# A change to a kernel

A Trainium2 kernel in Tile for eight cores. Each change is traced through the code before it is run; then its result is given, and at the end why.

## The inputs

From the reference program:

~~~python
D_MODEL = 1024
BATCH = 1
SEQ = 1024
DEPTH = 1
GRID_W = 64
MIX_WIDTH = D_MODEL
NA_HEADS = 8
NA_HEAD_DIM = 64
NA_WIDTH = NA_HEADS * NA_HEAD_DIM
NA_WIN_R = 8
NA_WIN_C = 16
NA_QCB = 16
NA_KCB = 32
NA_NCB = GRID_W // NA_QCB
HG_HEADS = 4
HG_DK = 128
HG_DV = 128
HG_FDIM = HG_HEADS * HG_DK
HG_WIDTH = HG_HEADS * HG_DV
HG_CHUNK = 64
D_FF = 4 * D_MODEL
RMS_EPS = 1e-6
SPLIT_SIZES = (NA_WIDTH, NA_WIDTH, NA_WIDTH, HG_FDIM, HG_FDIM, HG_FDIM, HG_WIDTH, HG_WIDTH)
D_IN_PROJ = 3 * NA_WIDTH + 3 * HG_FDIM + 2 * HG_WIDTH
kernel_name = "hybrid_natten_hgrn2_encoder_block"
_drawn_inputs = setup_float32
def setup_float32(seed: int = 0) -> dict:
    key = jax.random.key(0)
    ks = jax.random.split(key, 14)
    f32 = jnp.float32
    nrm = lambda k, shape, s: jax.random.normal(k, shape, f32) * s
    return {
        "x": jax.random.normal(ks[0], (BATCH, SEQ, D_MODEL), f32),
        "w_in": nrm(ks[1], (DEPTH, D_MODEL, D_IN_PROJ), D_MODEL ** -0.5),
        "w_out": nrm(ks[2], (DEPTH, MIX_WIDTH, D_MODEL), MIX_WIDTH ** -0.5),
        "attn_norm_w": 1.0 + nrm(ks[3], (DEPTH, D_MODEL), 0.02),
        "mlp_norm_w": 1.0 + nrm(ks[4], (DEPTH, D_MODEL), 0.02),
        "q_norm_w": 1.0 + nrm(ks[5], (DEPTH, NA_HEAD_DIM), 0.02),
        "k_norm_w": 1.0 + nrm(ks[6], (DEPTH, NA_HEAD_DIM), 0.02),
        "rpb": nrm(ks[7], (DEPTH, NA_HEADS, 2 * NA_WIN_R - 1, 2 * NA_WIN_C - 1), 0.02),
        "hg_norm_w": 1.0 + nrm(ks[8], (DEPTH, HG_DV), 0.02),
        "lb_fwd": 1.0 + nrm(ks[9], (DEPTH + 1, HG_FDIM), 0.1),
        "lb_bwd": 1.0 + nrm(ks[10], (DEPTH + 1, HG_FDIM), 0.1),
        "w_up": nrm(ks[11], (DEPTH, D_MODEL, D_FF), D_MODEL ** -0.5),
        "w_down": nrm(ks[12], (DEPTH, D_FF, D_MODEL), D_FF ** -0.5),
    }
def setup_float32(seed=0):
    import zlib
    import numpy as np
    out = dict(_drawn_inputs(seed))
    spreads = {}
    factors = {'attn_norm_w': 3.204,
     'mlp_norm_w': 10.432,
     'q_norm_w': 8.0,
     'k_norm_w': 8.0,
     'rpb': 64.0,
     'hg_norm_w': 6.439}
    for name, (base, spread) in spreads.items():
        noise = np.random.default_rng([zlib.crc32(name.encode()), seed]).standard_normal(out[name].shape)
        drawn = base * np.exp(spread * noise) if base else spread * noise
        out[name] = __import__('jax').numpy.asarray(drawn.astype(out[name].dtype))
    for name, factor in factors.items():
        out[name] = (out[name] * factor).astype(out[name].dtype)
    return out
def setup_inputs():
    return {k: jnp.asarray(v).astype(jnp.bfloat16) for k, v in setup_float32(0).items()}
~~~

## The kernel

This version passes the check below. Lines that stand in the diff are not repeated here, as marked.

~~~python
import numpy as np
import concourse.bass as bass
from concourse import mybir
F32 = mybir.dt.float32
BF = mybir.dt.bfloat16
U8 = mybir.dt.uint8
ALU = mybir.AluOpType
ACT = mybir.ActivationFunctionType
AX = mybir.AxisListType
NEG = -1.0e9
def input_shard_spec():
    return {}
def _bf16(a):
    import ml_dtypes
    return np.ascontiguousarray(a).astype(ml_dtypes.bfloat16)
def _tables():
    full = np.zeros((2, 128, 896), np.float32)
    inter = np.zeros((2, 128, 640), np.float32)
    for o in range(2):
        for qr in range(2):
            for qc in range(64):
                qcol = 63 - qc if o else qc
                st = min(max(qcol - 8, 0), 48)
                for kc in range(64):
                    kcol = 63 - kc if o else kc
                    bad = not (st <= kcol < st + 16)
                    for j in range(14):
                        if bad:
                            full[o, qr * 64 + qc, j * 64 + kc] = NEG
                    for j in range(10):
                        dr = j - 4 - qr
                        ok = (-4 <= dr <= 3) if o == 0 else (-3 <= dr <= 4)
                        if bad or not ok:
                            inter[o, qr * 64 + qc, j * 64 + kc] = NEG
    eye = np.eye(128, dtype=np.float32)
    perm = np.stack([eye, eye[::-1]])
    return full, inter, perm
def _level_masks():
    m = np.zeros((6, 128, 32), np.uint8)
    for p in range(128):
        j = p % 32
        m[0, p, j] = 1
        for n, s in enumerate((1, 2, 4, 8, 16)):
            for i in range(32):
                if i // (2 * s) == j // (2 * s) and i // s == j // s + 1:
                    m[n + 1, p, i] = 1
    return np.ascontiguousarray(m.transpose(1, 0, 2))
def kernel(tc, ins, outs):
    nc = tc.nc
    V, S, G, T = nc.vector, nc.scalar, nc.gpsimd, nc.tensor
# ... lines 51 to 143 stand in the diff
        deps = ([bulk[-2]] if len(bulk) > 1 else []) + ([after] if after is not None else [])
# ... lines 145 to 188 stand in the diff
        if flip[0] % 2:
# ... lines 190 to 221 stand in the diff
    V.tensor_copy(out=rp2[:], in_=pr1[:])
    pr2 = pa(F32, [15, 31])
# ... lines 224 to 249 stand in the diff
    fch = [ph.tile([128, 512], F32, name=f"fch{i}") for i in range(2)]
    ktok = ph.tile([128, 8, 128], BF, name="ktok")
    def hg_levels(hf):
        q, k = qt[hf], kt[hf]
        V.memset(adg[hf][:], 0.0)
        pd = pw([128, 6, 128])
        pf = pa()
        def small(n, qq):
            for c in range(4):
                for r in range(4):
                    lo = c * 128 + r * 32
                    T.matmul(
                        pd[r * 32 : r * 32 + 32, n, c * 32 : c * 32 + 32],
                        k[:, lo : lo + 32],
                        qq[:, lo : lo + 32],
                        start=True,
                        stop=True,
                        tile_position=(0, r * 32),
                    )
            V.copy_predicated(
                out=adg[hf][:],
                mask=lvl[:, n, :].unsqueeze(1).broadcast_to([128, 4, 32]),
                data=pd[:, n, :].rearrange("p (c i) -> p c i", i=32),
            )
        small(0, q0[hf])
        fcur = f1[hf][:]
        foff = 0
        for n, s in enumerate((1, 2, 4, 8, 16, 32, 64)):
            if s <= 16:
                small(n + 1, q)
            elif s == 32:
                for c in range(4):
                    for r in (0, 64):
                        lo = c * 128 + r
                        T.matmul(pf[r : r + 32, lo + 32 : lo + 64], k[:, lo : lo + 32], q[:, lo + 32 : lo + 64], start=True, stop=True, tile_position=(0, r))
            else:
                for c in range(4):
                    lo = c * 128
                    T.matmul(pf[0:64, lo + 64 : lo + 128], k[:, lo : lo + 64], q[:, lo + 64 : lo + 128], start=True, stop=True, tile_position=(0, 0))
            nb = 512 // (2 * s)
            fv = fcur.rearrange("p (n t) -> p n t", t=2)
            qv = q[:].rearrange("p (n t s) -> p n t s", t=2, s=s)
            kv = k[:].rearrange("p (n t s) -> p n t s", t=2, s=s)
            V.tensor_tensor(out=qv[:, :, 1, :], in0=qv[:, :, 1, :], in1=fv[:, :, 0].unsqueeze(2).broadcast_to([128, nb, s]), op=ALU.mult)
            G.tensor_tensor(out=kv[:, :, 0, :], in0=kv[:, :, 0, :], in1=fv[:, :, 1].unsqueeze(2).broadcast_to([128, nb, s]), op=ALU.mult)
            nxt = fch[hf][:, foff : foff + nb]
            G.tensor_tensor(out=nxt, in0=fv[:, :, 0], in1=fv[:, :, 1], op=ALU.mult)
            fcur = nxt
            foff += nb
        pfv = pf[:].rearrange("p (c i) -> p c i", i=128)
        cs = slice(hf * 4, hf * 4 + 4)
        S.copy(out=a_sb[0:64, cs, 64:128], in_=pfv[0:64, :, 64:128])
        S.copy(out=a_sb[0:32, cs, 32:64], in_=pfv[0:32, :, 32:64])
        S.copy(out=a_sb[64:96, cs, 96:128], in_=pfv[64:96, :, 96:128])
        for r in range(4):
# ... lines 305 to 317 stand in the diff
        n = 4 if hf == 0 else 3
        for c in range(n):
            cc = hf * 4 + c
            T.matmul(pu[:, c * 128 : (c + 1) * 128], ktok[:, cc, :], hv[:, cc, :], start=True, stop=True)
        for c in range(n):
            cc = hf * 4 + c
            src = pu[:, c * 128 : (c + 1) * 128]
            if cc == 0:
                V.tensor_copy(out=sst[:, 1, :], in_=src)
            else:
                V.scalar_tensor_tensor(out=sst[:, cc + 1, :], in0=sst[:, cc, :], scalar=f128[hf][:, c : c + 1], in1=src, op0=ALU.mult, op1=ALU.add)
        po = pa()
        for c in range(4):
            cc = hf * 4 + c
            o = po[:, c * 128 : (c + 1) * 128]
            T.matmul(o, a_sb[:, cc, :], hv[:, cc, :], start=True, stop=cc == 0)
            if cc:
                T.matmul(o, qt[hf][:, c * 128 : (c + 1) * 128], sst[:, cc, :], start=False, stop=True)
        for c in range(4):
# ... lines 337 to 404 stand in the diff
    for k in range(8):
        T.matmul(pg[:], xoT[:, k, :], w_g[:, k, :], start=k == 0, stop=k == 7)
    tg = ph.tile([128, 512], F32, tag="junk", name="tg", bufs=2)
    S.activation(out=tg[:], in_=pg[:], func=ACT.Tanh, scale=0.5)
    V.tensor_scalar(out=tg[:], in0=tg[:], scalar1=0.5, scalar2=0.5, op0=ALU.mult, op1=ALU.add)
    V.tensor_tensor(out=sg[:], in0=pg[:], in1=tg[:], op=ALU.mult)
    for k in range(4, 8):
        G.tensor_scalar(out=w_out[:, k, :], in0=w_out[:, k, :], scalar1=prmT[:, 14:15], scalar2=1.0, op0=ALU.mult, op1=ALU.mult)
    with tc.collective(replica_groups=groups, shared_outs=[recv[:]], sems=1) as cc:
        inc = cc.remote_dma_broadcast_einops(recv[:], snd[:], remote_sem=cc.sems[0], rearrange="R P S F -> S P R F")
        arrived = cc.wait_inc(cc.sems[0], inc, acquire=[recv[:]])
    for j in range(N_EARLY, 16):
        load_up(j, arrived if j == N_EARLY else None)
    es1.close()
    mp = es.enter_context(tc.sbuf_pool(name="mlp", bufs=1))
    w_dn = mp.tile([128, 32, 1024], BF, name="w_dn")
    wdn_d = ins["w_down"][0].rearrange("(k p) c -> p k c", p=128)
    for j in range(16):
        bulk_dma(w_dn[:, j * 2 : (j + 1) * 2, :], wdn_d[:, j * 2 : (j + 1) * 2, :])
# ... lines 424 to 436 stand in the diff
    ors = mp.tile([128, 4], F32, name="ors")
    V.reduce_sum(out=oss[:], in_=osq[:].rearrange("p (h v) -> p h v", v=128), axis=AX.X)
    rstd(ors[:], oss[:], 128, 4)
    yh = mp.tile([128, 512], BF, name="yh")
    for h in range(4):
        hs = slice(h * 128, (h + 1) * 128)
# ... lines 443 to 469 stand in the diff
    V.reciprocal(out=r2[:], in_=r2[:])
    aT = mp.tile([128, 32, 128], BF, name="aT")
    for j in range(8):
        pu = pa()
        for b in range(4):
            for k in range(8):
                T.matmul(pu[:, b * 128 : (b + 1) * 128], w_up[:, k, j * 512 + b * 128 : j * 512 + (b + 1) * 128], hwT[:, k, :], start=k == 0, stop=k == 7)
        rl = mp.tile([128, 512], BF, tag="rl", name="rl", bufs=3)
        S.activation(out=rl[:], in_=pu[:], func=ACT.Relu)
        V.tensor_tensor(out=aT[:, j * 4 : j * 4 + 4, :].rearrange("p k t -> p (k t)"), in0=rl[:], in1=rl[:], op=ALU.mult)
    NP = 4
# ... lines 481 to 496 stand in the diff
        for a0, hb, src in ((1, 15, gv[64:128, :, 0, :]), (0, 14, gv[0:64, :, 1, :])):
            dst = bass.AP(out.tensor if hasattr(out, "tensor") else out, hb * 65536 + n * cw, [[1024, 64], [-131072, 4], [1, cw]])
            SP.dma_start(out=dst, in_=src)
    es.close()
~~~

## The check

Each version is built for the chip and then run in the instruction-level simulator with its race detector on. The run must end, and the outputs must be finite and agree with the reference within bounds. A version can fail by a data race, a semaphore race, a deadlock, NaN or inf, wrong values, a read of memory that it has not written, or a refusal by the build. The simulator fills memory that was never written with NaN and refuses most reads of bytes that still belong to an earlier tile. Tile gives a tile its slot at its first write; tiles of one tag take their slots in the order in which the code first writes them, while other ready work may be reordered; a deadlock over slots is found when the kernel is built.

## Change 1, to the kernel above

~~~diff
--- before.py
+++ after.py
@@ -51,93 +51,94 @@
     x = ins["x"]
     out = outs[0]
     groups = [list(range(8))]
-    pid = nc.sync.snap(nc.sync.partition_id())
-    odd = nc.sync.snap(pid % 2)
-    hgh = nc.sync.snap(pid // 2)
+    SP = nc.sync
+    pid = SP.snap(SP.partition_id())
+    odd = SP.snap(pid % 2)
+    hgh = SP.snap(pid // 2)
+    apid = S.snap(S.partition_id())
+    aodd = S.snap(apid % 2)
+    ahgh = S.snap(apid // 2)
     full_np, inter_np, perm_np = _tables()
-    mask_d = nc.inline_tensor(_bf16(np.concatenate([full_np, inter_np], axis=2)[:, ::-1]), "mask_tab")
-    perm_d = nc.inline_tensor(_bf16(perm_np), "perm_tab")
+    tabs_np = -np.concatenate([full_np, inter_np], axis=2)
+    perms_np = np.concatenate([perm_np, np.stack([np.eye(128, dtype=np.float32)] * 2), np.stack([np.eye(128, dtype=np.float32)[::-1]] * 2)], axis=2)
+    perms_np = np.concatenate([perms_np, np.zeros((2, 128, 1), np.float32)], axis=2)
+    perms_np[1, :, 384] = 1.0
+    mask_d = nc.inline_tensor(_bf16(tabs_np), "mask_tab")
+    perm_d = nc.inline_tensor(_bf16(perms_np), "perm_tab")
     lvl_d = nc.inline_tensor(_level_masks(), "lvl_tab")
-    odd_np = np.zeros((2, 128, 1), np.float32)
-    odd_np[1] = 1.0
-    odd_d = nc.inline_tensor(odd_np, "odd_tab")
     rpb_pad = nc.dram_tensor("rpb_pad", [15, 128], BF)
     from contextlib import ExitStack
     es = ExitStack()
     wpool = es.enter_context(tc.sbuf_pool(name="wts", bufs=1))
     psum = es.enter_context(tc.psum_pool(name="psum", bufs=1))
-    def pa(dt=F32, shape=None, bufs=4):
+    def pa(dt=F32, shape=None):
         n = 512 if dt == F32 else 1024
-        return psum.tile(shape or [128, n], dt, tag="pa", name="pa", bufs=bufs)
+        return psum.tile(shape or [128, n], dt, tag="pa", name="pa", bufs=4)
     def pw(shape):
         return psum.tile(shape, F32, tag="pw", name="pw", bufs=2)
-    ident = wpool.tile([128, 128], BF, name="ident")
-    anti = wpool.tile([128, 128], BF, name="anti")
+    perms = wpool.tile([128, 385], BF, name="perms")
+    perm, ident, anti = perms[:, 0:128], perms[:, 128:256], perms[:, 256:384]
     w_out = wpool.tile([128, 8, 1024], BF, name="w_out")
     w_up = wpool.tile([128, 8, 4096], BF, name="w_up")
     x_own = wpool.tile([128, 1024], BF, name="x_own")
     sg = wpool.tile([128, 512], F32, name="sg")
-    mlpw = wpool.tile([128, 1024], BF, name="mlpw")
     recv = wpool.tile([128, 8, 192], BF, name="recv")
     prmT = wpool.tile([128, 24], F32, name="prmT")
     mhalf = wpool.tile([128, 16], F32, name="mhalf")
+    eps = wpool.tile([128, 1], F32, name="eps")
     es1 = ExitStack()
     ph = es1.enter_context(tc.sbuf_pool(name="ph1", bufs=1))
     xs = [ph.tile([128, 1024], BF, name=f"xs{m}") for m in range(8)]
     xT = ph.tile([128, 8, 1024], BF, name="xT")
-    perm = ph.tile([128, 128], BF, name="perm")
     w_t = ph.tile([128, 8, 320], BF, name="w_t")
     w_q = ph.tile([128, 8, 128], BF, name="w_q")
     w_f = ph.tile([128, 8, 128], BF, name="w_f")
     w_g = ph.tile([128, 8, 512], BF, name="w_g")
     prm = ph.tile([24, 128], BF, name="prm")
-    oddt = ph.tile([128, 1], F32, name="oddt")
     masks = ph.tile([128, 1536], BF, name="masks")
     tab = ph.tile([128, 1536], BF, name="tab")
     lvl = ph.tile([128, 6, 32], U8, name="lvl")
-    SP = nc.sync
+    rp = ph.tile([15, 31], BF, name="rp")
+    pm15 = ph.tile([15, 15], BF, name="pm15")
+    pm31 = ph.tile([31, 31], BF, name="pm31")
     wi = ins["w_in"][0].rearrange("(k p) c -> p k c", p=128)
+    S.preload_act_table(ACT.Sqrt)
+    V.memset(prm[:], 0.0)
+    V.memset(eps[:], 1e-6)
     V.memset(mhalf[:], -0.5)
-    V.memset(prm[:], 0.0)
-    id24 = ph.tile([24, 24], BF, name="id24")
-    SP.dma_start(out=id24[:], in_=perm_d[0, 0:24, 0:24])
-    SP.dma_start(out=perm[:], in_=perm_d[bass.ds(odd, 1), :, :].rearrange("o p c -> (o p) c"))
-    for m in range(4):
+    wz = ph.tile([128, 1024], BF, tag="xo", name="wz")
+    V.memset(wz[:, 0:640], 0.0)
+    def load_x(m):
         off = SP.snap(odd * ((7 - 2 * m) * 128) + m * 128)
         SP.dma_start(out=xs[m][:], in_=x[0, bass.ds(off, 128), :])
-    rp = ph.tile([15, 31], BF, name="rp")
-    SP.dma_start(out=rp[:], in_=ins["rpb"][0, bass.ds(pid, 1), :, :].rearrange("o r c -> (o r) c"))
-    pm15 = ph.tile([15, 15], BF, name="pm15")
-    pm31 = ph.tile([31, 31], BF, name="pm31")
-    o15 = SP.snap(odd * 113)
-    o31 = SP.snap(odd * 97)
-    SP.dma_start(out=pm15[:], in_=perm_d[bass.ds(odd, 1), 0:15, bass.ds(o15, 15)].rearrange("o p c -> (o p) c"))
-    SP.dma_start(out=pm31[:], in_=perm_d[bass.ds(odd, 1), 0:31, bass.ds(o31, 31)].rearrange("o p c -> (o p) c"))
-    SP.dma_start(out=ident[:], in_=perm_d[0, :, :])
-    SP.dma_start(out=anti[:], in_=perm_d[1, :, :])
-    SP.dma_start(out=prm[0:8, :], in_=ins["attn_norm_w"][0].rearrange("(k p) -> k p", p=128))
-    SP.dma_start(out=prm[8:10, :], in_=ins["lb_fwd"][:, bass.ds(SP.snap(hgh * 128), 128)])
-    SP.dma_start(out=prm[10:12, :], in_=ins["lb_bwd"][:, bass.ds(SP.snap(hgh * 128), 128)])
-    SP.dma_start(out=prm[12:13, 0:64], in_=ins["q_norm_w"][:, :])
-    SP.dma_start(out=prm[13:14, 0:64], in_=ins["k_norm_w"][:, :])
-    SP.dma_start(out=prm[14:15, :], in_=ins["hg_norm_w"][:, :])
-    SP.dma_start(out=oddt[:], in_=odd_d[bass.ds(odd, 1), :, :].rearrange("o p c -> (o p) c"))
+    def one(ap):
+        return ap.rearrange("o p c -> (o p) c")
+    S.dma_start(out=perms[:], in_=one(perm_d[bass.ds(aodd, 1), :, :]))
+    S.dma_start(out=prm[0:8, :], in_=ins["attn_norm_w"][0].rearrange("(k p) -> k p", p=128))
+    S.dma_start(out=prm[8:10, :], in_=ins["lb_fwd"][:, bass.ds(S.snap(ahgh * 128), 128)])
+    S.dma_start(out=prm[10:12, :], in_=ins["lb_bwd"][:, bass.ds(S.snap(ahgh * 128), 128)])
+    S.dma_start(out=prm[12:13, 0:64], in_=ins["q_norm_w"][:, :])
+    S.dma_start(out=prm[13:14, 0:64], in_=ins["k_norm_w"][:, :])
+    S.dma_start(out=prm[14:15, :], in_=ins["hg_norm_w"][:, :])
+    S.dma_start(out=prm[16:24, :], in_=ins["mlp_norm_w"][0].rearrange("(k p) -> k p", p=128))
+    S.dma_start(out=rp[:], in_=one(ins["rpb"][0, bass.ds(apid, 1), :, :]))
+    S.dma_start(out=pm15[:], in_=one(perm_d[bass.ds(aodd, 1), 0:15, bass.ds(S.snap(aodd * 113), 15)]))
+    S.dma_start(out=pm31[:], in_=one(perm_d[bass.ds(aodd, 1), 0:31, bass.ds(S.snap(aodd * 97), 31)]))
+    for m in range(4):
+        load_x(m)
     SP.dma_start(out=w_f[:], in_=wi[:, :, bass.ds(SP.snap(hgh * 128 + 2048 + odd * 512), 128)])
     SP.dma_start(out=w_q[:], in_=wi[:, :, bass.ds(SP.snap(hgh * 128 + 1536), 128)])
     for m in range(4, 8):
-        off = SP.snap(odd * ((7 - 2 * m) * 128) + m * 128)
-        SP.dma_start(out=xs[m][:], in_=x[0, bass.ds(off, 128), :])
+        load_x(m)
     for g in range(2):
         SP.dma_start(out=w_t[:, :, g * 64 : g * 64 + 64], in_=wi[:, :, bass.ds(SP.snap(pid * 64 + g * 512), 64)])
     SP.dma_start(out=w_t[:, :, 128:256], in_=wi[:, :, bass.ds(SP.snap(hgh * 128 + 3072), 128)])
     SP.dma_start(out=w_t[:, :, 256:320], in_=wi[:, :, bass.ds(SP.snap(pid * 64 + 1024), 64)])
-    SP.dma_start(out=masks[:], in_=mask_d[bass.ds(odd, 1), :, :].rearrange("o p c -> (o p) c"))
     SP.dma_start(out=lvl[:], in_=lvl_d[:, :, :])
+    SP.dma_start(out=masks[:], in_=one(mask_d[bass.ds(odd, 1), :, :]))
     e0 = SP.snap((pid + odd * (15 - 2 * pid)) % 16)
     SP.dma_start(out=x_own[0:64, :], in_=x[0, bass.ds(SP.snap(e0 * 64), 64), :])
     SP.dma_start(out=x_own[64:128, :], in_=x[0, bass.ds(SP.snap((15 - e0) * 64), 64), :])
-    SP.dma_start(out=w_g[:], in_=wi[:, :, 3584:4096])
-    SP.dma_start(out=mlpw[:], in_=ins["mlp_norm_w"][0:1, :].partition_broadcast(128).rearrange("p o c -> p (o c)"))
     bulk = []
     def bulk_dma(out, in_, after=None):
         d = SP.dma_start(out=out, in_=in_)
@@ -145,44 +146,37 @@
         for prev in deps:
             tc.add_manual_dep(d.ins, prev.ins.name, mybir.DependencyInfo(mybir.DependencyClass.Sync, mybir.DependencyReason.DATA), reason="pace")
         bulk.append(d)
-    wout_d = ins["w_out"][0].rearrange("(k p) c -> p k c", p=128)
-    for j in range(4):
-        bulk_dma(w_out[:, 2 * j : 2 * j + 2, :], wout_d[:, 2 * j : 2 * j + 2, :])
-    wup_d = ins["w_up"][0].rearrange("(k p) c -> p k c", p=128)
-    def load_up(j, after=None):
-        bulk_dma(w_up[:, :, j * 256 : (j + 1) * 256], wup_d[:, :, j * 256 : (j + 1) * 256], after)
-    N_EARLY = 10
-    for j in range(N_EARLY):
-        load_up(j)
+    pz = pa()
+    for _ in range(14):
+        T.matmul(pz[:], wz[:, 0:128], wz[:, 128:640], start=True, stop=True)
     pp = pa(BF, [128, 24])
-    T.transpose(pp[:], prm[:], id24[:])
+    T.transpose(pp[:], prm[:], perms[0:24, 128:152])
     V.tensor_copy(out=prmT[:], in_=pp[:])
     c1 = ph.tile([128, 1], F32, name="c1")
     c0 = ph.tile([128, 1], F32, name="c0")
     nc1 = ph.tile([128, 1], F32, name="nc1")
-    df = ph.tile([128, 3], F32, name="df")
+    df = ph.tile([128, 4], F32, name="df")
+    V.tensor_copy(out=df[:, 3:4], in_=perms[:, 384:385])
     V.tensor_tensor(out=df[:, 0:1], in0=prmT[:, 8:9], in1=prmT[:, 9:10], op=ALU.subtract)
     V.tensor_tensor(out=df[:, 1:2], in0=prmT[:, 10:11], in1=prmT[:, 11:12], op=ALU.subtract)
     V.tensor_tensor(out=df[:, 2:3], in0=df[:, 1:2], in1=df[:, 0:1], op=ALU.subtract)
-    V.scalar_tensor_tensor(out=df[:, 0:1], in0=df[:, 2:3], scalar=oddt[:, 0:1], in1=df[:, 0:1], op0=ALU.mult, op1=ALU.add)
-    S.activation(out=df[:, 1:2], in_=df[:, 0:1], func=ACT.Tanh, scale=0.5)
-    V.tensor_scalar(out=c1[:], in0=df[:, 1:2], scalar1=-0.25, scalar2=0.25, op0=ALU.mult, op1=ALU.add)
-    V.tensor_scalar(out=c0[:], in0=df[:, 1:2], scalar1=0.25, scalar2=0.75, op0=ALU.mult, op1=ALU.add)
-    V.tensor_scalar(out=nc1[:], in0=c1[:], scalar1=-1.0, scalar2=None, op0=ALU.mult)
+    V.scalar_tensor_tensor(out=df[:, 0:1], in0=df[:, 2:3], scalar=df[:, 3:4], in1=df[:, 0:1], op0=ALU.mult, op1=ALU.add)
     qkw = ph.tile([64, 1], F32, name="qkw")
-    V.tensor_scalar(out=qkw[:], in0=prmT[0:64, 12:13], scalar1=prmT[0:64, 13:14], scalar2=0.125, op0=ALU.mult, op1=ALU.mult)
+    V.tensor_scalar(out=qkw[:], in0=prmT[0:64, 12:13], scalar1=prmT[0:64, 13:14], scalar2=-0.125, op0=ALU.mult, op1=ALU.mult)
     def rstd(dst, ss, n, cols):
         G.tensor_scalar(out=dst, in0=ss, scalar1=1.0 / n, scalar2=1e-6, op0=ALU.mult, op1=ALU.add)
         G.tensor_tensor(out=dst, in0=dst, in1=mhalf[:, 0:cols], op=ALU.pow)
+    def rstd_act(dst, ss, n):
+        S.activation(out=dst, in_=ss, func=ACT.Sqrt, scale=1.0 / n, bias=eps[:])
+        V.reciprocal(out=dst, in_=dst)
     ss = ph.tile([128, 9], F32, name="ss")
     rs = ph.tile([128, 9], F32, name="rs")
-    def norm_block(m, tile, on_act):
+    def square_sum(m, tile, on_act):
         junk = ph.tile([128, 1024], BF, tag="junk", name="junk", bufs=2)
         if on_act:
             S.activation(out=junk[:], in_=tile[:], func=ACT.Square, accum_out=ss[:, m : m + 1])
         else:
             V.tensor_tensor_reduce(out=junk[:], in0=tile[:], in1=tile[:], op0=ALU.mult, op1=ALU.add, scale=1.0, scalar=0.0, accum_out=ss[:, m : m + 1])
-        rstd(rs[:, m : m + 1], ss[:, m : m + 1], 1024, 1)
     flip = [0]
     def evict_scaled(o, i, col):
         flip[0] += 1
@@ -190,32 +184,49 @@
             V.tensor_scalar(out=o, in0=i, scalar1=col, scalar2=None, op0=ALU.mult)
         else:
             S.activation(out=o, in_=i, func=ACT.Copy, scale=col)
-    for m in range(8):
-        norm_block(m, xs[m], m % 2 == 0)
-        V.tensor_scalar(out=xs[m][:], in0=xs[m][:], scalar1=rs[:, m : m + 1], scalar2=None, op0=ALU.mult)
+    def norm_pair(m):
+        square_sum(m, xs[m], True)
+        square_sum(m + 1, xs[m + 1], False)
+        rstd_act(rs[:, m : m + 2], ss[:, m : m + 2], 1024)
+        for i in (m, m + 1):
+            V.tensor_scalar(out=xs[i][:], in0=xs[i][:], scalar1=rs[:, i : i + 1], scalar2=None, op0=ALU.mult)
+    norm_pair(0)
+    norm_pair(2)
     th = [ph.tile([128, 512], F32, name=f"th{i}") for i in range(2)]
     f1 = [ph.tile([128, 512], F32, name=f"f1{i}") for i in range(2)]
     qt = [ph.tile([128, 512], BF, name=f"qt{i}") for i in range(2)]
     kt = [ph.tile([128, 512], BF, name=f"kt{i}") for i in range(2)]
     q0 = [ph.tile([128, 512], BF, name=f"q0{i}") for i in range(2)]
-    def half_proj(hf):
+    def transpose_half(hf):
         tok = slice(hf * 512, hf * 512 + 512)
         for k in range(8):
             pt = pa(BF, [128, 512])
             for b in range(4):
-                T.transpose(pt[:, b * 128 : (b + 1) * 128], xs[hf * 4 + b][:, k * 128 : (k + 1) * 128], perm[:])
+                T.transpose(pt[:, b * 128 : (b + 1) * 128], xs[hf * 4 + b][:, k * 128 : (k + 1) * 128], perm)
             evict_scaled(xT[:, k, tok], pt[:], prmT[:, k : k + 1])
+    def project_half(hf):
+        tok = slice(hf * 512, hf * 512 + 512)
         pf = pa()
         for k in range(8):
             T.matmul(pf[:], w_f[:, k, :], xT[:, k, tok], start=k == 0, stop=k == 7)
+        pq = pa()
+        for k in range(8):
+            T.matmul(pq[:], w_q[:, k, :], xT[:, k, tok], start=k == 0, stop=k == 7)
         S.activation(out=th[hf][:], in_=pf[:], func=ACT.Tanh, scale=0.5)
         V.tensor_scalar(out=f1[hf][:], in0=th[hf][:], scalar1=c1[:], scalar2=c0[:], op0=ALU.mult, op1=ALU.add)
         G.tensor_scalar(out=kt[hf][:], in0=th[hf][:], scalar1=nc1[:], scalar2=c1[:], op0=ALU.mult, op1=ALU.add)
-        pq = pa()
-        for k in range(8):
-            T.matmul(pq[:], w_q[:, k, :], xT[:, k, tok], start=k == 0, stop=k == 7)
         S.copy(out=q0[hf][:], in_=pq[:])
         V.tensor_tensor(out=qt[hf][:], in0=pq[:], in1=f1[hf][:], op=ALU.mult)
+    transpose_half(0)
+    norm_pair(4)
+    norm_pair(6)
+    S.activation(out=df[:, 1:2], in_=df[:, 0:1], func=ACT.Tanh, scale=0.5)
+    V.tensor_scalar(out=c1[:], in0=df[:, 1:2], scalar1=-0.25, scalar2=0.25, op0=ALU.mult, op1=ALU.add)
+    V.tensor_scalar(out=c0[:], in0=df[:, 1:2], scalar1=0.25, scalar2=0.75, op0=ALU.mult, op1=ALU.add)
+    V.tensor_scalar(out=nc1[:], in0=c1[:], scalar1=-1.0, scalar2=None, op0=ALU.mult)
+    project_half(0)
+    transpose_half(1)
+    project_half(1)
     pr1 = pa(F32, [31, 15])
     T.matmul(pr1[:], rp[:], pm15[:], start=True, stop=True)
     rp2 = ph.tile([31, 15], BF, name="rp2")
@@ -224,26 +235,22 @@
     T.matmul(pr2[:], rp2[:], pm31[:], start=True, stop=True)
     rpp = ph.tile([15, 128], BF, name="rpp")
     V.memset(rpp[:], 0.0)
-    V.tensor_copy(out=rpp[:, 48:79], in_=pr2[:])
-    G.dma_start(out=rpb_pad[:, :], in_=rpp[:])
+    V.tensor_scalar(out=rpp[:, 48:79], in0=pr2[:], scalar1=-1.0, scalar2=None, op0=ALU.mult)
+    SP.dma_start(out=rpb_pad[:, :], in_=rpp[:])
     rel = ph.tile([128, 896], BF, name="rel")
     for qr in range(2):
         src = bass.AP(rpb_pad, qr * 128, [[1, 64], [128, 14], [1, 64]])
-        G.dma_start(out=rel[qr * 64 : qr * 64 + 64, :].rearrange("p (j c) -> p j c", c=64), in_=src)
-    G.tensor_tensor(out=tab[:, 0:896], in0=rel[:], in1=masks[:, 0:896], op=ALU.add)
-    G.tensor_tensor(out=tab[:, 896:1536], in0=rel[:, 128:768], in1=masks[:, 896:1536], op=ALU.add)
-    half_proj(0)
-    half_proj(1)
-    qkr = ph.tile([128, 8, 128], F32, name="qkr")
-    hv = ph.tile([128, 8, 128], BF, name="hv")
-    va = ph.tile([128, 8, 64], BF, name="va")
-    for m in range(8):
-        pt = pa(F32, [128, 320])
-        for k in range(8):
-            T.matmul(pt[:], xT[:, k, m * 128 : (m + 1) * 128], w_t[:, k, :], start=k == 0, stop=k == 7)
-        S.copy(out=qkr[:, m, :], in_=pt[:, 0:128])
-        V.tensor_copy(out=hv[:, m, :], in_=pt[:, 128:256])
-        S.copy(out=va[:, m, :], in_=pt[:, 256:320])
+        SP.dma_start(out=rel[qr * 64 : qr * 64 + 64, :].rearrange("p (j c) -> p j c", c=64), in_=src)
+    SP.dma_start(out=w_g[:], in_=wi[:, :, 3584:4096])
+    wout_d = ins["w_out"][0].rearrange("(k p) c -> p k c", p=128)
+    for j in range(4):
+        bulk_dma(w_out[:, 2 * j : 2 * j + 2, :], wout_d[:, 2 * j : 2 * j + 2, :])
+    wup_d = ins["w_up"][0].rearrange("(k p) c -> p k c", p=128)
+    def load_up(j, after=None):
+        bulk_dma(w_up[:, :, j * 256 : (j + 1) * 256], wup_d[:, :, j * 256 : (j + 1) * 256], after)
+    N_EARLY = 13
+    for j in range(N_EARLY):
+        load_up(j)
     a_sb = ph.tile([128, 8, 128], BF, name="a_sb")
     G.memset(a_sb[:], 0.0)
     adg = [ph.tile([128, 4, 32], BF, name=f"adg{i}") for i in range(2)]
@@ -305,13 +312,84 @@
             G.tensor_copy(out=a_sb[r * 32 : r * 32 + 32, cs, r * 32 : r * 32 + 32], in_=adg[hf][r * 32 : r * 32 + 32, :, :])
         pt = pa(BF, [128, 512])
         for c in range(4):
-            T.transpose(pt[:, c * 128 : (c + 1) * 128], k[:, c * 128 : (c + 1) * 128], ident[:])
+            T.transpose(pt[:, c * 128 : (c + 1) * 128], k[:, c * 128 : (c + 1) * 128], ident)
         S.copy(out=ktok[:, cs, :].rearrange("p c d -> p (c d)"), in_=pt[:])
         return fcur
     f128 = [hg_levels(0), hg_levels(1)]
+    qkr = ph.tile([128, 8, 128], F32, name="qkr")
+    hv = ph.tile([128, 8, 128], BF, name="hv")
+    va = ph.tile([128, 8, 64], BF, name="va")
+    for m in range(8):
+        pt = pa(F32, [128, 320])
+        for k in range(8):
+            T.matmul(pt[:], xT[:, k, m * 128 : (m + 1) * 128], w_t[:, k, :], start=k == 0, stop=k == 7)
+        S.copy(out=qkr[:, m, :], in_=pt[:, 0:128])
+        V.tensor_copy(out=hv[:, m, :], in_=pt[:, 128:256])
+        S.copy(out=va[:, m, :], in_=pt[:, 256:320])
+    for lo, hi in ((0, 512), (512, 896)):
+        pt = pa(F32, [128, hi - lo])
+        T.matmul(pt[:], anti, rel[:, lo:hi], start=True, stop=True)
+        V.tensor_tensor(out=tab[:, lo:hi], in0=pt[:], in1=masks[:, lo:hi], op=ALU.add)
+        a, b = max(lo, 128), min(hi, 768)
+        V.tensor_tensor(out=tab[:, a + 768 : b + 768], in0=pt[:, a - lo : b - lo], in1=masks[:, a + 768 : b + 768], op=ALU.add)
     snd = ph.tile([128, 8, 192], BF, name="snd")
     def send_slots(b):
         return (2 * b, 2 * b + 1) if b < 4 else (2 * (7 - b) + 1, 2 * (7 - b))
+    qss = ph.tile([128, 16], F32, name="qss")
+    qrs = ph.tile([128, 16], F32, name="qrs")
+    qkn = ph.tile([128, 8, 128], BF, name="qkn")
+    qT = ph.tile([64, 1024], BF, name="qT")
+    kT = ph.tile([64, 1024], BF, name="kT")
+    for hf in range(2):
+        cs = slice(hf * 4, hf * 4 + 4)
+        c8 = slice(hf * 8, hf * 8 + 8)
+        sq = ph.tile([128, 4, 128], F32, tag="sq", name="sq")
+        S.activation(out=sq[:], in_=qkr[:, cs, :], func=ACT.Square)
+        V.reduce_sum(out=qss[:, c8], in_=sq[:].rearrange("p m (t d) -> p (m t) d", d=64), axis=AX.X)
+        rstd(qrs[:, c8], qss[:, c8], 64, 8)
+        V.tensor_tensor(
+            out=qkn[:, cs, :].rearrange("p m (t d) -> p (m t) d", d=64),
+            in0=qkr[:, cs, :].rearrange("p m (t d) -> p (m t) d", d=64),
+            in1=qrs[:, c8].unsqueeze(2).broadcast_to([128, 8, 64]),
+            op=ALU.mult,
+        )
+        pt = pa(BF, [64, 1024])
+        for m in range(4):
+            T.transpose(pt[:, m * 128 : (m + 1) * 128], qkn[:, hf * 4 + m, 0:64], ident)
+            T.transpose(pt[:, 512 + m * 128 : 512 + (m + 1) * 128], qkn[:, hf * 4 + m, 64:128], ident)
+        S.activation(out=qT[:, hf * 512 : hf * 512 + 512], in_=pt[:, 0:512], func=ACT.Copy, scale=qkw[:])
+        V.tensor_copy(out=kT[:, hf * 512 : hf * 512 + 512], in_=pt[:, 512:1024])
+    for m in range(8):
+        if m < 2:
+            k0, nk, t0 = 0, 4, (3 - m) * 128
+        elif m < 6:
+            k0, nk, t0 = m - 2, 5, 896
+        else:
+            k0, nk, t0 = 4, 4, (4 - m + 3) * 128
+        w = nk * 128
+        sc = pw([128, 640])
+        for lo, hi in ((0, 512), (512, w)):
+            if hi > lo:
+                T.matmul(sc[:, lo:hi], qT[:, m * 128 : (m + 1) * 128], kT[:, k0 * 128 + lo : k0 * 128 + hi], start=True, stop=True)
+        nm = ph.tile([128, 1], F32, tag="nm", name="nm", bufs=3)
+        sb = ph.tile([128, 640], F32, tag="sb", name="sb", bufs=2)
+        V.tensor_tensor_reduce(out=sb[:, 0:w], in0=sc[:, 0:w], in1=tab[:, t0 : t0 + w], op0=ALU.add, op1=ALU.min, scale=1.0, scalar=3.0e38, accum_out=nm[:])
+        p_sb = ph.tile([128, 640], BF, tag="p_sb", name="p_sb", bufs=2)
+        rsum = ph.tile([128, 1], F32, tag="rsum", name="rsum", bufs=3)
+        S.activation(out=p_sb[:, 0:w], in_=sb[:, 0:w], func=ACT.Exp, bias=nm[:], scale=-1.0, accum_out=rsum[:])
+        rin = ph.tile([128, 1], F32, tag="rin", name="rin", bufs=3)
+        V.reciprocal(out=rin[:], in_=rsum[:])
+        pt = pa(BF, [128, 640])
+        for b in range(nk):
+            T.transpose(pt[:, b * 128 : (b + 1) * 128], p_sb[:, b * 128 : (b + 1) * 128], ident)
+        pT = ph.tile([128, 640], BF, tag="pT", name="pT", bufs=2)
+        V.tensor_copy(out=pT[:, 0:w], in_=pt[:, 0:w])
+        py = pa(F32, [128, 64])
+        for b in range(nk):
+            T.matmul(py[:], pT[:, b * 128 : (b + 1) * 128], va[:, k0 + b, :], start=b == 0, stop=b == nk - 1)
+        lo, hi = send_slots(m)
+        V.tensor_scalar(out=snd[0:64, lo, 0:64], in0=py[0:64, :], scalar1=rin[0:64, :], scalar2=None, op0=ALU.mult)
+        V.tensor_scalar(out=snd[64:128, hi, 0:64], in0=py[64:128, :], scalar1=rin[64:128, :], scalar2=None, op0=ALU.mult)
     sst = ph.tile([128, 8, 128], BF, name="sst")
     for hf in range(2):
         pu = pa()
@@ -337,68 +415,14 @@
             lo, hi = send_slots(hf * 4 + c)
             S.copy(out=snd[0:64, lo, 64:192], in_=po[0:64, c * 128 : (c + 1) * 128])
             V.tensor_copy(out=snd[64:128, hi, 64:192], in_=po[64:128, c * 128 : (c + 1) * 128])
-    qss = ph.tile([128, 16], F32, name="qss")
-    qrs = ph.tile([128, 16], F32, name="qrs")
-    qkn = ph.tile([128, 8, 128], BF, name="qkn")
-    qT = ph.tile([64, 1024], BF, name="qT")
-    kT = ph.tile([64, 1024], BF, name="kT")
-    for hf in range(2):
-        cs = slice(hf * 4, hf * 4 + 4)
-        c8 = slice(hf * 8, hf * 8 + 8)
-        sq = ph.tile([128, 4, 128], F32, tag="sq", name="sq")
-        S.activation(out=sq[:], in_=qkr[:, cs, :], func=ACT.Square)
-        V.reduce_sum(out=qss[:, c8], in_=sq[:].rearrange("p m (t d) -> p (m t) d", d=64), axis=AX.X)
-        rstd(qrs[:, c8], qss[:, c8], 64, 8)
-        V.tensor_tensor(
-            out=qkn[:, cs, :].rearrange("p m (t d) -> p (m t) d", d=64),
-            in0=qkr[:, cs, :].rearrange("p m (t d) -> p (m t) d", d=64),
-            in1=qrs[:, c8].unsqueeze(2).broadcast_to([128, 8, 64]),
-            op=ALU.mult,
-        )
-        pt = pa(BF, [64, 1024])
-        for m in range(4):
-            T.transpose(pt[:, m * 128 : (m + 1) * 128], qkn[:, hf * 4 + m, 0:64], ident[:])
-            T.transpose(pt[:, 512 + m * 128 : 512 + (m + 1) * 128], qkn[:, hf * 4 + m, 64:128], ident[:])
-        S.activation(out=qT[:, hf * 512 : hf * 512 + 512], in_=pt[:, 0:512], func=ACT.Copy, scale=qkw[:])
-        V.tensor_copy(out=kT[:, hf * 512 : hf * 512 + 512], in_=pt[:, 512:1024])
-    for m in range(8):
-        if m < 2:
-            k0, nk, t0 = 0, 4, (3 - m) * 128
-        elif m < 6:
-            k0, nk, t0 = m - 2, 5, 896
-        else:
-            k0, nk, t0 = 4, 4, (4 - m + 3) * 128
-        w = nk * 128
-        sc = pw([128, 640])
-        for lo, hi in ((0, 512), (512, w)):
-            if hi > lo:
-                T.matmul(sc[:, lo:hi], anti[:], tab[:, t0 + lo : t0 + hi], start=True, stop=False)
-                T.matmul(sc[:, lo:hi], qT[:, m * 128 : (m + 1) * 128], kT[:, k0 * 128 + lo : k0 * 128 + hi], start=False, stop=True)
-        nm = ph.tile([128, 1], F32, tag="nm", name="nm", bufs=3)
-        V.tensor_reduce(out=nm[:], in_=sc[:, 0:w], axis=AX.X, op=ALU.max, negate=True)
-        p_sb = ph.tile([128, 640], BF, tag="p_sb", name="p_sb", bufs=3)
-        rsum = ph.tile([128, 1], F32, tag="rsum", name="rsum", bufs=3)
-        S.activation(out=p_sb[:, 0:w], in_=sc[:, 0:w], func=ACT.Exp, bias=nm[:], accum_out=rsum[:])
-        rin = ph.tile([128, 1], F32, tag="rin", name="rin", bufs=3)
-        V.reciprocal(out=rin[:], in_=rsum[:])
-        pt = pa(BF, [128, 640])
-        for b in range(nk):
-            T.transpose(pt[:, b * 128 : (b + 1) * 128], p_sb[:, b * 128 : (b + 1) * 128], ident[:])
-        pT = ph.tile([128, 640], BF, tag="pT", name="pT", bufs=3)
-        V.tensor_copy(out=pT[:, 0:w], in_=pt[:, 0:w])
-        py = pa(F32, [128, 64])
-        for b in range(nk):
-            T.matmul(py[:], pT[:, b * 128 : (b + 1) * 128], va[:, k0 + b, :], start=b == 0, stop=b == nk - 1)
-        lo, hi = send_slots(m)
-        V.tensor_scalar(out=snd[0:64, lo, 0:64], in0=py[0:64, :], scalar1=rin[0:64, :], scalar2=None, op0=ALU.mult)
-        V.tensor_scalar(out=snd[64:128, hi, 0:64], in0=py[64:128, :], scalar1=rin[64:128, :], scalar2=None, op0=ALU.mult)
-    norm_block(8, x_own, True)
-    xo = ph.tile([128, 1024], BF, name="xo")
+    square_sum(8, x_own, True)
+    rstd(rs[:, 8:9], ss[:, 8:9], 1024, 1)
+    xo = ph.tile([128, 1024], BF, tag="xo", name="xo")
     V.tensor_scalar(out=xo[:], in0=x_own[:], scalar1=rs[:, 8:9], scalar2=None, op0=ALU.mult)
     xoT = ph.tile([128, 8, 128], BF, name="xoT")
     pt = pa(BF, [128, 1024])
     for k in range(8):
-        T.transpose(pt[:, k * 128 : (k + 1) * 128], xo[:, k * 128 : (k + 1) * 128], ident[:])
+        T.transpose(pt[:, k * 128 : (k + 1) * 128], xo[:, k * 128 : (k + 1) * 128], ident)
     for k in range(8):
         V.tensor_scalar(out=xoT[:, k, :], in0=pt[:, k * 128 : (k + 1) * 128], scalar1=prmT[:, k : k + 1], scalar2=None, op0=ALU.mult)
     pg = pa()
@@ -424,13 +448,13 @@
     mixT = mp.tile([128, 8, 128], BF, name="mixT")
     pm = pa(BF, [128, 512])
     for r in range(4):
-        T.transpose(pm[0:64, r * 128 : (r + 1) * 128], recv[:, 2 * r, 0:64], ident[:])
-        T.transpose(pm[64:128, r * 128 : (r + 1) * 128], recv[:, 2 * r + 1, 0:64], anti[:])
+        T.transpose(pm[0:64, r * 128 : (r + 1) * 128], recv[:, 2 * r, 0:64], ident)
+        T.transpose(pm[64:128, r * 128 : (r + 1) * 128], recv[:, 2 * r + 1, 0:64], anti)
     S.copy(out=mixT[:, 0:4, :].rearrange("p k t -> p (k t)"), in_=pm[:])
     po = pa()
     rv = recv[:].rearrange("p (h d) f -> p h d f", d=2)
-    T.matmul(po[:].rearrange("p (h v) -> p h v", v=128), ident[:], rv[:, :, 0, 64:192], start=True, stop=False)
-    T.matmul(po[:].rearrange("p (h v) -> p h v", v=128), anti[:], rv[:, :, 1, 64:192], start=False, stop=True)
+    T.matmul(po[:].rearrange("p (h v) -> p h v", v=128), ident, rv[:, :, 0, 64:192], start=True, stop=False)
+    T.matmul(po[:].rearrange("p (h v) -> p h v", v=128), anti, rv[:, :, 1, 64:192], start=False, stop=True)
     osq = mp.tile([128, 512], F32, name="osq")
     S.activation(out=osq[:], in_=po[:], func=ACT.Square)
     oss = mp.tile([128, 4], F32, name="oss")
@@ -443,27 +467,28 @@
         V.scalar_tensor_tensor(out=yh[:, hs], in0=po[:, hs], scalar=ors[:, h : h + 1], in1=sg[:, hs], op0=ALU.mult, op1=ALU.mult)
     pm2 = pa(BF, [128, 512])
     for h in range(4):
-        T.transpose(pm2[:, h * 128 : (h + 1) * 128], yh[:, h * 128 : (h + 1) * 128], ident[:])
+        T.transpose(pm2[:, h * 128 : (h + 1) * 128], yh[:, h * 128 : (h + 1) * 128], ident)
     S.copy(out=mixT[:, 4:8, :].rearrange("p k t -> p (k t)"), in_=pm2[:])
-    hres = mp.tile([128, 1024], F32, name="hres")
+    hres = mp.tile([128, 1024], BF, name="hres")
     pho = [pa(), pa()]
     for k in range(8):
         for n in range(2):
             T.matmul(pho[n][:], mixT[:, k, :], w_out[:, k, n * 512 : (n + 1) * 512], start=k == 0, stop=k == 7)
-    hw = mp.tile([128, 1024], BF, name="hw")
     hwT = mp.tile([128, 8, 128], BF, name="hwT")
     hss = mp.tile([128, 2], F32, name="hss")
     hjunk = mp.tile([128, 512], BF, name="hjunk")
     for n in range(2):
         ns = slice(n * 512, (n + 1) * 512)
         V.tensor_tensor(out=hres[:, ns], in0=pho[n][:], in1=x_own[:, ns], op=ALU.add)
-        V.tensor_tensor(out=hw[:, ns], in0=hres[:, ns], in1=mlpw[:, ns], op=ALU.mult)
-        S.activation(out=hjunk[:], in_=hres[:, ns], func=ACT.Square, accum_out=hss[:, n : n + 1])
         pt = pa(BF, [128, 512])
         for b in range(4):
             k = n * 4 + b
-            T.transpose(pt[:, b * 128 : (b + 1) * 128], hw[:, k * 128 : (k + 1) * 128], ident[:])
-        V.tensor_copy(out=hwT[:, n * 4 : n * 4 + 4, :].rearrange("p k t -> p (k t)"), in_=pt[:])
+            T.transpose(pt[:, b * 128 : (b + 1) * 128], hres[:, k * 128 : (k + 1) * 128], ident)
+        for b in range(4):
+            k = n * 4 + b
+            evict_scaled(hwT[:, k, :], pt[:, b * 128 : (b + 1) * 128], prmT[:, 16 + k : 17 + k])
+    for n in range(2):
+        S.activation(out=hjunk[:], in_=hres[:, n * 512 : n * 512 + 512], func=ACT.Square, accum_out=hss[:, n : n + 1])
     r2 = mp.tile([128, 1], F32, name="r2")
     V.tensor_tensor(out=r2[:], in0=hss[:, 0:1], in1=hss[:, 1:2], op=ALU.add)
     V.tensor_scalar(out=r2[:], in0=r2[:], scalar1=1.0 / 1024, scalar2=1e-6, op0=ALU.mult, op1=ALU.add)
@@ -481,16 +506,20 @@
     cw = 1024 // NP
     fin = [mp.tile([128, cw], BF, name=f"fin{n}") for n in range(NP)]
     got = [mp.tile([128, 8, cw], BF, name=f"got{n}") for n in range(NP)]
+    ov = out[0].rearrange("(a d t) c -> t a d c", d=2, t=64)
+    with tc.collective(replica_groups=groups, shared_outs=[g[:] for g in got], sems=NP) as cc:
+        incs = []
+        for n in range(NP):
+            ns = slice(n * cw, (n + 1) * cw)
+            pd = pa(F32, [128, cw])
+            for k in range(32):
+                T.matmul(pd[:], aT[:, k, :], w_dn[:, k, ns], start=k == 0, stop=k == 31)
+            V.scalar_tensor_tensor(out=fin[n][:], in0=pd[:], scalar=r2[:], in1=hres[:, ns], op0=ALU.mult, op1=ALU.add)
+            incs.append(cc.remote_dma_broadcast_einops(got[n][:], fin[n][:], remote_sem=cc.sems[n], repeat="R p f -> S p R f"))
+        for n in range(NP):
+            cc.wait_inc(cc.sems[n], incs[n], acquire=[got[n][:]])
     for n in range(NP):
         ns = slice(n * cw, (n + 1) * cw)
-        pd = pa(F32, [128, cw])
-        for k in range(32):
-            T.matmul(pd[:], aT[:, k, :], w_dn[:, k, ns], start=k == 0, stop=k == 31)
-        V.scalar_tensor_tensor(out=fin[n][:], in0=pd[:], scalar=r2[:], in1=hres[:, ns], op0=ALU.mult, op1=ALU.add)
-        with tc.collective(replica_groups=groups, shared_outs=[got[n][:]], sems=1) as cc:
-            inc = cc.remote_dma_broadcast_einops(got[n][:], fin[n][:], remote_sem=cc.sems[0], repeat="R p f -> S p R f")
-            cc.wait_inc(cc.sems[0], inc, acquire=[got[n][:]])
-        ov = out[0].rearrange("(a d t) c -> t a d c", d=2, t=64)
         gv = got[n][:].rearrange("p (a d) c -> p a d c", d=2)
         SP.dma_start(out=ov[:, 0:4, 0, ns], in_=gv[0:64, :, 0, :])
         SP.dma_start(out=ov[:, 0:4, 1, ns], in_=gv[64:128, :, 1, :])
~~~

### Trace

1. Hunks in order.
 - Setup: `apid/aodd/ahgh` on Scalar. `perm_d` becomes [2,128,385], `mask_d` is negated and no longer row-reversed, and `odd_d`, `id24`, `oddt` and `mlpw` go. New tiles are `perms`, `eps` and `wz` (tag "xo"). Small loads move to the Scalar queue, and the `prm` rows 16:24 gain `mlp_norm_w`.
 - Warm-up: 14 matmuls into `pz` (tag "pa"). `qkw` turns negative. `rstd_act`, `square_sum`, `norm_pair`, and the `transpose_half`/`project_half` split appear.
 - rpb: `rpp` is negated, and its DRAM round trip moves from GpSimd to SP. `w_g` and the bulk loads follow it, with N_EARLY at 13.
 - After `hg_levels`: the `w_t` projection, `tab` through an `anti` matmul, then attention with `sb`, then the state part.
 - MLP: `hres` becomes bf16, and the weight is applied in `evict_scaled`.
 - Tail: one collective with four semaphores.

2. Table columns. `perms_np` is perm 0:128, eye 128:256, reversed eye 256:384, flag 384. `perms_np[1, :, 384] = 1.0` matches `df[:, 3:4]`, copied from `perms[:, 384:385]`. `perms[0:24, 128:152]` is eye(24). For odd cores `pm15` starts at column 113, inside 0:128, rows 0:15 of the reversed eye: row 0 has its one at 127, local column 14, so it is the 15-wide reversal. `pm31` starts at 97 and ends at 127 likewise. All columns are in bounds.

3. Does every moved load land before its reader? `prm` is zeroed by Vector, then rows 0-14 and 16-23 are loaded by Scalar; row 15 stays zero. The transpose reads all 24 rows, and `prmT` has 24 columns. Tile orders these by access. `eps` and `mhalf` are memset before use. `wz[:, 0:640]` is written, and exactly 0:128 and 128:640 are read. `xo` takes the same tag later, after the 14 matmuls release `wz`. `pz` has no reader, so it frees its bank after the last matmul; the fifth "pa" tile can follow.

4. Is the sign chain right? `qkw` holds -0.125·q·k weights, so `sc` = -score. `rpp` = -bias, and masks are +1e9 where bad. `T.matmul(pt[:], anti, rel[:, lo:hi]...)` gives rel with rows reversed, and masks are no longer reversed, so row p is rel[127-p]+mask[p], what the old anti matmul over the reversed mask gave. `tab` is the negated bias plus mask. Then `sb = sc + tab`, and `op1=ALU.min` with start 3.0e38 gives nm = min(sb) = -max(score). `Exp` of -sb + nm equals score - max, at most 0. Masked entries give exp(-1e9) = 0. Signs agree.

5. Columns of `tab`. Trip one, lo=0, hi=512: a=128, b=512, tab[896:1280] from pt[128:512]. Trip two, 512..896: a=512, b=768, tab[1280:1536] from pt[0:256]. All 1536 are written. Reads: m=0 takes 384:896, m=3 takes 896:1536, m=7 takes 0:512. Each is covered.

6. Operand legality. `tensor_tensor_reduce` reads one PSUM input (`sc`) and one SBUF input (`tab`); the Trainium skill's PSUM page permits at most one tensor input from PSUM for Vector. The `tab` adds are likewise one PSUM and one SBUF. No GpSimd instruction touches PSUM. The `anti` outputs are 512 and 384 fp32, each within one bank.

7. PSUM banks: "pa" is four banks; "pw" is two slots of two banks (3072 bytes largest). Eight in all, unchanged. In the MLP, `evict_scaled` alternates Vector and Scalar on one `pt` bank; could both read it at once? Tile serializes two engines on the same bank within a tensor, so no collision.

8. Slots of "pa" in first-write order: `pz`, `pp`, eight `pt`, `pf`, `pq`, eight more, `pf`, `pq`, `pr1`, `pr2`, then `hg_levels`. Does any holder wait on a later tile? `pf`/`pq` are drained by Scalar and Vector using c1, c0 and nc1, which are written before `project_half(0)` from `df`. No circular wait. In attention, `pt` then `py` drain in sequence; `po` and `pu` come after.

9. SP now carries the `rpb_pad` write, which waits until `rpp` exists. `rpp` needs xs 0-7, w_f and w_q (issued earlier on SP) and rp, pm15, pm31 (Scalar queue). The `rel` loads, w_g, the bulk loads and the output stores come behind it in the code, and `rpp` needs none of them. No cycle. Is the DRAM read ordered after the write? DMAs on one queue are not ordered by the queue, as the Trainium skill's DMA page states. The ordering must be Tile's dependency on `rpb_pad`, the same tensor in `rpb_pad[:, :]` and `bass.AP(rpb_pad, ...)`. The printed handle lets that be found. Largest read index: 128+63+13·128+63 = 1918, below 1920.

10. SBUF bytes. Outer pool: w_up 65536, w_out 16384, x_own and sg 4096, recv 3072, perms 800, small about 192: 90080. Phase pool: xs and xT 32768; w_t, w_q, w_f, w_g 17408; masks and tab 6144; th, f1, fch 12288; qt, kt, q0 6144; junk 4096; rel 1792; a_sb, adg, ktok 4608; qkr, hv, va 7168; snd 3072; qkn, qT, kT, sq 8192; sb 5120; p_sb and pT 5120; sst, xo, xoT 6144; small tiles padded about 1600. That is about 121660. The total of about 211740 is below 212992 (208 KiB), with roughly 1.2 KiB left. It closes, narrowly.

11. Projection moved after `hg_levels`: `qkr`, `hv`, `va` are written before attention, and `hv` before the state part. `xT` survives. `snd` columns 0:64 and 64:192 are each filled for all eight slots.

12. MLP. `hres` bf16 is transposed, then scaled by column 16+k, the weight for channels k·128 onward: the same product as before, with one bf16 rounding of the residual; the output is bf16 too. `hss` and `r2` come from `hres`; Relu squared times `r2` is unchanged.

13. Tail collective. Four `got[n]` are shared outputs, each with its own `cc.sems[n]`, one broadcast and one `wait_inc`. No semaphore is met by two increments. Broadcast n reads `fin[n]` after its Vector write. Compute stands inside the context; it depends on `aT`, `w_dn`, `r2` and `hres`, none of which depends on the waits, which follow all broadcasts. All cores issue in the same order, so no cross-core cycle shows. The output DMAs read `got[n]` after its acquire.

14. Nothing found reaches a failure. The riskiest new access is the SP round trip through `rpb_pad`, closed by the shared tensor named in write and read; second is the compute inside the collective, which depends on none of the waits. The forecast is a pass, with residual doubt on the narrow SBUF margin.

Verdict before the run: it passes the check (chance of passing: 77 in 100).

### Result

The version passed the check.

## Why change 1 passed

A near version was refused by the build:

~~~text
ValueError: Not enough space for pool "ph1" with 121.3125 kb per partition, max_allocated=0 in MemoryType.SB. There was 119.875 kb per partition left
Pool allocated at kernel.py:113
~~~

From that version to this one:

~~~diff
--- before.py
+++ after.py
@@ -375,5 +375,5 @@
         sb = ph.tile([128, 640], F32, tag="sb", name="sb", bufs=2)
         V.tensor_tensor_reduce(out=sb[:, 0:w], in0=sc[:, 0:w], in1=tab[:, t0 : t0 + w], op0=ALU.add, op1=ALU.min, scale=1.0, scalar=3.0e38, accum_out=nm[:])
-        p_sb = ph.tile([128, 640], BF, tag="p_sb", name="p_sb", bufs=3)
+        p_sb = ph.tile([128, 640], BF, tag="p_sb", name="p_sb", bufs=2)
         rsum = ph.tile([128, 1], F32, tag="rsum", name="rsum", bufs=3)
         S.activation(out=p_sb[:, 0:w], in_=sb[:, 0:w], func=ACT.Exp, bias=nm[:], scale=-1.0, accum_out=rsum[:])
@@ -383,5 +383,5 @@
         for b in range(nk):
             T.transpose(pt[:, b * 128 : (b + 1) * 128], p_sb[:, b * 128 : (b + 1) * 128], ident)
-        pT = ph.tile([128, 640], BF, tag="pT", name="pT", bufs=3)
+        pT = ph.tile([128, 640], BF, tag="pT", name="pT", bufs=2)
         V.tensor_copy(out=pT[:, 0:w], in_=pt[:, 0:w])
         py = pa(F32, [128, 64])
~~~

The change could most easily have broken on SBUF space. The attention loop now also holds `sb = ph.tile([128, 640], F32, tag="sb", name="sb", bufs=2)`, 2 x 2560 = 5120 bytes per partition. The lines that keep it inside are `p_sb` and `pT` with `bufs=2`. Each slot is 640 x 2 = 1280 bytes, so dropping one slot from each saves 2560 bytes.

The near version differs only there. With `bufs=3` on both it was refused: "ph1" asked for 121.3125 kb (124224 bytes) against 119.875 kb (122752 bytes) left, 1472 bytes too many. Less 2560, this version asks for 121664 bytes, 118.8125 kb, and fits with 1088 bytes to spare. The tiles, each padded to 32 bytes, add up to exactly 121664. The rule is the builder's per-partition space check, given by the message.

Two slots per tag suffice: `p_sb` is freed by its transposes and `pT` by the `py` matmuls, and neither waits for a later trip. The other risk, the round trip through `rpb_pad`, is named by one tensor in the write and in `bass.AP(rpb_pad, ...)`. The race detector reported nothing there.

On a chip. No chip run of this version is shown, and a pass in the simulator leaves that open.

The trace in hindsight. The forecast was right. Step 10 decided it: its itemised 90080 bytes for the outer pool holds, and "about 121660" for "ph1" is 121664 on recount.

False in step 10: "roughly 1.2 KiB left". The message leaves 122752 bytes for "ph1", so the margin is 1088 bytes, 1.0625 KiB. The assumed 212992 total is 160 bytes above 90080 + 122752 = 212832.

False in step 13: "No semaphore is met by two increments". Each `cc.sems[n]` is raised by eight senders, 2 each; what matters is that one broadcast alone feeds each slot.

Inexact in step 8: `pf` is drained by the Tanh alone and `pq` by the copy and the multiply with `f1`, which needs `c1` and `c0`. `nc1` only feeds `kt`, which GpSimd makes from `th`, so no drain waits for it. The absence of a circular wait still holds.

Step 9 rested on Tile tracking `rpb_pad`. The pass settles that doubt for the simulator's race detector, and settles the doubt over the space margin.

To carry over. When a change adds a double-buffered fp32 tile to a nearly full pool, add up the pool's tiles per partition with bufs and 32-byte padding, and check whether lowered bufs on neighbouring tags pay for it.
